# A change to a kernel

A Trainium2 kernel in raw Bass. Each change is traced through the code before it is run; then its result is given, and at the end why.

## The inputs

From the reference program:

~~~python
D_MODEL = 1024
BATCH = 1
SEQ = 512
DEPTH = 1
HEAD_DIM = 64
N_META = 16
BLOCK = 128
NEG_INF = -1e30
SWA_WINDOW = 128
SWA_Q_HEADS = 8
SWA_KV_HEADS = 2
SWA_GROUP = SWA_Q_HEADS // SWA_KV_HEADS
FOX_HEADS = 8
LRU_WIDTH = D_MODEL // 2
LRU_BLOCKS = 8
LRU_BLOCK_DIM = LRU_WIDTH // LRU_BLOCKS
CONV_WIDTH = 4
LRU_C = 8.0
REL_BUCKETS = 32
REL_MAX_DIST = 128
D_FF = ((-(-8 * D_MODEL // 3)) + 255) // 256 * 256
N_BRANCH = 3
SPLIT_SIZES = (
    SWA_Q_HEADS * HEAD_DIM,
    SWA_KV_HEADS * HEAD_DIM,
    SWA_KV_HEADS * HEAD_DIM,
    FOX_HEADS * HEAD_DIM,
    FOX_HEADS * HEAD_DIM,
    FOX_HEADS * HEAD_DIM,
    FOX_HEADS,
    LRU_WIDTH,
    LRU_WIDTH,
    N_BRANCH * D_MODEL,
)
IN_COLS = sum(SPLIT_SIZES)
M_HEADS = 4
M_HEAD_DIM = 128
M_WIDTH = M_HEADS * M_HEAD_DIM
CHUNK = 64
D_HEADS = 4
D_HEAD_DIM = 64
D_V_DIM = 2 * D_HEAD_DIM
D_WIDTH = D_HEADS * D_V_DIM
ROPE_THETA = 500000.0
ROPE_DIM = D_HEAD_DIM // 4
Q_BLOCK = 128
N_GROUPS = 4
TOP_K = 2
EPS = 1e-6
def setup_inputs(seed=0):
    out = dict(first_inputs(seed))
    for name, value in second_inputs(seed + 1).items():
        if name != "x":
            out[name + "_2"] = value
    return out
def setup_inputs(seed=0):
    import zlib
    import numpy as np
    out = dict(_drawn_inputs(seed))
    spreads = {}
    factors = {'norm_mix': 3.549,
     'swa_sinks': 64.0,
     'lru_b_r': 8.0,
     'lru_b_i': 8.0,
     'norm1_w_2': 4.739,
     'b_igate_2': 193.353,
     'conv_b_2': 52.608,
     'mlstm_norm_w_2': 18.208,
     'q_norm_w_2': 7.626,
     'k_norm_w_2': 8.0,
     'lam_q1_2': 50.616,
     'lam_k1_2': 50.544,
     'lam_q2_2': 8.0,
     'lam_k2_2': 6.194,
     'subln_w_2': 16.701,
     'b_rg_2': 20.962,
     'b_re_2': 26.088,
     'norm2_w_2': 4.766}
    for name, (base, spread) in spreads.items():
        noise = np.random.default_rng([zlib.crc32(name.encode()), seed]).standard_normal(out[name].shape)
        drawn = base * np.exp(spread * noise) if base else spread * noise
        out[name] = __import__('jax').numpy.asarray(drawn.astype(out[name].dtype))
    for name, factor in factors.items():
        out[name] = (out[name] * factor).astype(out[name].dtype)
    return out
~~~

## The kernel

This version passes the check below. Parts that the changes do not touch are left out, as marked.

~~~python
from contextlib import ExitStack
import numpy as np
import concourse.bass as bass
from concourse import mybir
F32 = mybir.dt.float32
F32R = mybir.dt.float32r
BF16 = mybir.dt.bfloat16
I32 = mybir.dt.int32
U32 = mybir.dt.uint32
ALU = mybir.AluOpType
ACT = mybir.ActivationFunctionType
AX_X = mybir.AxisListType.X
P = 128
D = 1024
KC = D // P
S = 512
M = 16
T = S + M
# ... lines 19 to 21 left out
C1 = W1 // P
FF = 2816
FC = FF // P
# ... lines 25 to 44 left out
CW = dict(ident=P, halves=P, rope_swap=P, dist_mask=SKEW, inv_freq=1, onehot=SKEW, strict=P, expert=NE,
# ... lines 46 to 52 left out
def constants():
    c = np.zeros((P, CTOT), np.float32)
    r = np.arange(P)
    c[:, CO["ident"]:CO["ident"] + P] = np.eye(P)
# ... lines 57 to 73 left out
    c[:, CO["ids"]:CO["ids"] + 4 * NB] = np.stack([ids // 32, ids % 32], axis=2).reshape(4 * NB, P).T
# ... lines 75 to 91 left out
    def __call__(self, ins, k=1):
# ... lines 93 to 96 left out
TOK = (slice(0, T // 2), slice(T // 2, T))
def plan_dense():
    slabs, groups, bank_of, uses = [], {}, {}, [0] * 8
    turn = [0]
    def slab(name, kind, outs, banks=4):
        n = len(slabs)
        gs = []
        for o in outs:
            if kind == "W" and name[0] == "ffo":
# ... lines 106 to 113 left out
        slabs.append(dict(name=name, kind=kind, outs=gs, n=n))
# ... lines 115 to 147 left out
    for i in range(FC // 2):
# ... lines 149 to 152 left out
    for i in range(FC // 2):
        slab(("ffo", i), "W", feat("ffo", 0, 8, False) if i == FC // 2 - 1 else [])
# ... lines 155 to 176 left out
for _s in SLABS:
    if _s["kind"] == "W":
# ... lines 179 to 183 left out
W_SLABS = [s for s in SLABS if s["kind"] == "W"]
# ... lines 185 to 205 left out
def softmax_units(kind, tiles):
    units = []
    for pair in range(4):
        for i in range(NB):
            own = M + P * (i + 1)
            first = 0 if kind == "fox" or i == 0 else own - BAND
# ... lines 212 to 214 left out
            for lo, hi in zip(cuts, cuts[1:]):
                for side in range(2):
                    h = 2 * pair + side if kind == "fox" else pair + 4 * side
                    half = slice(DH * side, DH * side + DH)
                    vcol = slice(DH * side, DH * side + DH)
                    if kind == "fox":
# ... lines 221 to 229 left out
                    keys = tiles["k"][half, pair, first:own] if kind == "fox" else tiles["k"][half, first:own]
                    units.append(dict(kind=kind, pair=pair, side=side, i=i, h=h, q=tiles["q"][half, pair, P * i:P * i + P],
                                      k=keys[:, lo:hi], L=hi - lo,
                                      mask=(own - P - lo) if kind == "fox" and hi == own - first else None,
                                      bias=bias[:, lo:hi], start=lo == 0, end=hi == own - first,
                                      values=[(o - lo, v) for o, v in values if lo <= o < hi]))
    return units
def shared_events():
    mean = dict(ms=1, root=1, rms=1)
    norm = dict(squared=KC, summed=KC, bc=1, **mean)
    split = dict(normed=KC, hi=KC, lo=KC)
    families = [
# ... lines 242 to 244 left out
        ("merge", [("m1", dict(oh=3 * C1, ol=3 * C1, merged=2 * KC, hi=KC, lo=KC)),
                   ("m2", dict(oh=2, ol=2, merged=KC, hi=KC, lo=KC))]),
    ]
    out = {}
    for family, stages in families:
        before = {}
        for tag, events in stages:
            for event, n in events.items():
                out[f"{tag}_{event}"] = (f"{family}_{event}", before.get(event, 0))
                before[event] = before.get(event, 0) + n
    for chain, events in CHAINS.items():
        n = 0
        for event, count in events:
            out[event] = (chain, n)
            n += count
# ... lines 260 to 266 stand in the diff
               ("lam_abs", 1), ("lru_cols", 1), ("cols_b", 1), ("stage_ready", 8), ("conv_ready", 4), ("cum_ready", 2), ("lru_psum_read", 4), ("lru_scanned", 4), ("lru_done", 4),
               ("ada_summed", 24), ("mod_ready", 1), ("lam_prod", 2), ("h_final", 8), ("if_cum", 1),
               ("if_guard", 1), ("if_negm", 1), ("angles", 1), ("router_scaled", 1), ("ml_h", 4), ("ml_gated", 4), ("qk_roped", 8), ("df_normed", 4),
# ... lines 270 to 280 stand in the diff
    ctx = ExitStack()
    with ctx:
        sems, shared = {}, dict(SHARED)
        def S_(name):
            name = shared.get(name, (name, 0))[0]
            if name not in sems:
                sems[name] = ctx.enter_context(nc.semaphore(name))
            return sems[name]
        def when(name, value):
            return S_(name), shared.get(name, (name, 0))[1] + value
        base = (nc.sbuf_base + 63) // 64 * 64
        KB = 1024
        def at(name, kb, shape, dt=F32):
# ... lines 294 to 308 left out
        AHt = at("AH", 26, [KC, T], F32R)
        ALt = at("AL", 42.5, [KC, T], F32R)
        AH, AL = AHt[:, :, M:], ALt[:, :, M:]
# ... lines 312 to 322 left out
        kf = at("kf", W0 + 24, [C1, T])
        OLs = [at(f"OL{b}", W0 + 8 * b, [C1, S], F32R) for b in range(3)]
        ka = at("ka", W0 + 32.25, [T])
# ... lines 326 to 332 left out
        xc = at("xc", Z0, [C1, T])
        cv = at("cv", Z0 + 8.25, [C1, T])
        la = at("la", Z0 + 16.5, [C1, T])
        fl4 = at("fl4", Z0 + 24.75, [4, T])
        bd = at("bd", Z0 + 33, [2, C1, P])
        cbias = at("cbias", Z0, [8, T])
# ... lines 339 to 343 left out
        vt = at("vt", Z0 + 50.75, [T])
# ... lines 345 to 347 left out
        FH = at("FH", W0, [FC, S], F32R)
        FL_ = at("FLo", W0 + 44, [FC, S], F32R)
# ... lines 350 to 423 left out
        psum = ctx.enter_context(nc.psum_tensor("psum", [P, 8 * 512], F32))[:]
        def bank(b, n=512, at_=0):
            return psum[:, 512 * b + at_:512 * b + at_ + n]
        def K(name, w=None):
            return cst[:, CO[name]:CO[name] + (w or CW[name])]
        ident = K("ident")
        wsq = small[:, 208:224].rearrange("p (n j) -> p n j", j=2)
        here = K("onehot", 2 * NB * NPAIR).rearrange("p (n j) -> p n j", j=NPAIR)
        rest3 = K("onehot", 256 + 2 * 2 * NB)[:, 256:].rearrange("p (c n) -> p c n", c=2)
        ids = K("ids").rearrange("p (n j) -> p n j", j=2)
        wr = K("dist_mask", KC * (NG + NE)).rearrange("p (k n) -> p k n", k=KC)
        ada_acc = [K("dist_mask", 256), K("onehot", 256)]
        vfm = [K("dist_mask", 256), K("onehot", 256)]
        def col(name, c=0, n=1):
# ... lines 438 to 443 stand in the diff
            k, i = name[0], name[1]
            def kview(w, n, nk=KC):
                return dst[:, 0:nk * n].rearrange("p (k n) -> p k n", k=nk), w.rearrange("(k p) n -> p k n", p=P)
            def cols(w, c0, n):
                return [kview(w[:, c0:c0 + n], n)]
            w1, w2 = a["w_in"][0], a["w_in_2"][0]
            if k == "qa":
                res = []
                for hh in range(2):
                    for j in range(2):
                        h = 4 * j + 2 * i + hh
                        d_ = dst[:, 0:KC * 256].rearrange("p (k n) -> p k n", k=KC)[:, :, P * hh + DH * j:P * hh + DH * j + DH]
# ... lines 456 to 501 left out
        for s in SLABS:
            if s["kind"] == "W":
# ... lines 504 to 526 left out
        fox = softmax_units("fox", dict(q=QO[:, 1], k=kf, v=vf, vm=vfm, bias=cbias))
# ... lines 528 to 573 left out
        extra_dmas = [
            (rel[0:32, 0:8], a["rel_bias_table"]),
            (sinkb[:, 0:8], a["swa_sinks"][0].partition_broadcast(P)),
# ... lines 577 to 579 left out
            (rb[:, 0:4], a["b_rg_2"][0].partition_broadcast(P)),
            (rb[:, 4:36], a["b_re_2"][0].partition_broadcast(P)),
# ... lines 582 to 622 left out
        def _(sp):
# ... lines 624 to 629 left out
            for s in SLABS:
                if s["kind"] == "A":
# ... lines 632 to 680 left out
        def _(pool):
            nc.gpsimd.memset(ones, 1.0).then_inc(S_("pool_set"), 1)
            nc.gpsimd.memset(maskb, 0.0).then_inc(S_("pool_set"), 1)
            nc.gpsimd.memset(bd, 0.0).then_inc(S_("pool_set"), 1)
            nc.gpsimd.memset(small[:, 255:256], EPS).then_inc(S_("pool_set"), 1)
            for dst, src in vec_dmas[len(ROWS_A):] + extra_dmas:
                pool.dma_start(dst, src).then_inc(S_("params"), 16)
            pool.wait_ge(*when("pool_set", 4))
            nc.gpsimd.affine_select(out=maskb, in_=maskb, compare_op=ALU.is_ge, fill=-NEG, base=0,
                                    pattern=[[-1, P]], channel_multiplier=1).then_inc(S_("pool_set"), 1)
            for g, w in enumerate(("lru_w_r", "lru_w_i")):
                for j in range(2):
                    pool.dma_start(bd[DH * j:DH * j + DH, g, :, DH * j:DH * j + DH],
                                   a[w][0].rearrange("(c j) i o -> j i c o", j=2)[j]).then_inc(S_("bd_landed"), 16)
            nc.gpsimd.memset(maskT, 0.0).then_inc(S_("pool_set"), 1)
# ... lines 696 to 701 stand in the diff
            pool.wait_ge(*when("ada_used", 24))
            for w, c0, n in ((a["w_rg_2"], 0, NG), (a["w_re_2"], NG, NE)):
                pool.dma_start(wr[:, :, c0:c0 + n], w[0].rearrange("(k p) n -> p k n", p=P)).then_inc(S_("router_landed"), 16)
            pool.wait_ge(*when("gs_rows", 1))
            for n in range(2):
                pool.dma_start(gs_dram[n].rearrange("(c p) -> c p", p=P), gsT[0:KC, P * n:P * n + P]).then_inc(S_("gs_written"), 16)
            pool.wait_ge(*when("gs_written", 32))
            for n, x in enumerate((gain8, shift8)):
                pool.dma_start(x, gs_dram[n].rearrange("(p k) -> p k", p=P)).then_inc(S_("gs_landed"), 16)
            def gather(t):
                if t >= 2:
                    pool.wait_ge(*when("tx_done", t - 1))
# ... lines 714 to 753 left out
        def _(act):
# ... lines 755 to 759 left out
            def feed(h):
                while fed[0] <= min(h, last_h):
# ... lines 762 to 767 left out
                    nc.scalar.activation(WH[:, fed[0] % HL, 0:w], raw[:, fed[0] % RAW, 0:w], ACT.Copy
# ... lines 769 to 791 left out
            nc.scalar.activation(identb, ident, ACT.Copy).then_inc(S_("identb_ready"), 1)
            feed(1)
            for u in range(2 * NB):
                t, half = u // 2, u % 2
                act.wait_ge(*when("xt_ready", u + 1))
                nc.scalar.activation(hT[:, 4 * half:4 * half + 4, P * t:P * t + P],
                                     bank(4 + u % 2).rearrange("p (k n) -> p k n", k=4), ACT.Copy
                                     ).then_inc(S_("xt_copied"), 1)
                act.wait_ge(*when("un_ready", u + 1))
                nc.scalar.activation(AH[:, 4 * half:4 * half + 4, P * t:P * t + P],
                                     utmp[:, u % 2, :].rearrange("p (k n) -> p k n", k=4), ACT.Copy
                                     ).then_inc(S_("uh_ready"), 1)
            act.wait_ge(*when("um_ready", 1))
            nc.scalar.activation(AHt[:, :, 0:M], utmp[:, 0, 0:KC * M].rearrange("p (k n) -> p k n", k=KC), ACT.Copy
                                 ).then_inc(S_("umh_ready"), 1)
            act.wait_ge(*when("lam_abs", 1))
            nc.scalar.activation(small[:, 36:40], small[:, 32:36], ACT.Exp, scale=-1.0).then_inc(S_("lam_exp"), 1)
            def copy_out(g, dst, src, scale=1.0, func=ACT.Copy):
                nc.scalar.activation(dst, src, func, scale=scale).then_inc(S_(f"bank_free{BANK[g][0]}"), 1)
            def lru_gates(c):
                act.wait_ge(*when("lru_cols", 1))
                act.wait_ge(*when("lru_mm", c + 1))
                r, g = psum[:, 2048:2048 + T], psum[:, 3072:3072 + T]
                link(nc.scalar.activation(r, r, ACT.Tanh, scale=0.5, bias=small[:, 8 + c:9 + c]))
                link(nc.scalar.activation(g, g, ACT.Tanh, scale=0.5, bias=small[:, 12 + c:13 + c]))
                ls = small[:, 4 + c:5 + c]
# ... lines 818 to 829 stand in the diff
                    split_outputs(2, QO[:, 0], [("mix_out", 7), ("dense_ready", GROUPS[done] + 1), ("m1_ol", 2 * C1)], C1 - 1)
                if at_ == FOX_OUT:
                    split_outputs(1, QO[:, 1], [("mix_out", 4), ("dense_ready", GROUPS[SLAB_OF[("branch", 0, 1)]["outs"][-1]] + 1),
                                                ("m1_ol", C1)])
                if at_ in t_at:
                    k = t_at[at_]
                    n = P * len(steps[k]["values"])
                    if k == 0:
                        act.wait_ge(*when("lru_done", C1))
                    act.wait_ge(*when("mix_pt", k + 1))
                    if k:
                        act.wait_ge(*when("mix_pv", k))
                    nc.scalar.activation(PT[:, :, 0:n], psum[:, 512 * 5:512 * 7].rearrange("p (m n) -> p m n", m=2)[:, :, 0:n], ACT.Copy
                                         ).then_inc(S_("mix_pt_copied"), 1)
                if at_ in qk_at and steps[qk_at[at_]]["end"]:
                    for n in (at_, at_ + 1):
# ... lines 846 to 851 left out
                        if parts[n]["kind"] == "swa":
# ... lines 853 to 855 left out
                if at_ in pv_at and steps[pv_at[at_]]["last"]:
                    w = steps[pv_at[at_]]
                    act.wait_ge(*when("mix_pv", pv_at[at_] + 1))
                    if w is steps[-1]:
                        nc.scalar.activation(OH[:, C1 - 1, :], bank(7), ACT.Copy).then_inc(S_("m1_oh"), 1)
                        return
                    nc.scalar.activation(QO[:, 1 if w["kind"] == "fox" else 0, w["pair"], :], bank(7), ACT.Copy
# ... lines 863 to 874 left out
            def norm_split(tag, shift):
                o = 52 if tag == "n_one" else 44
                root(tag, stat[:, o:o + 4], stat[:, o - 4:o])
                for n in range(KC):
                    act.wait_ge(*when(tag + "_normed", n + 1))
                    if shift is None:
                        ins = nc.scalar.activation(AH[:, n, :], nout[:, n % 2, :], ACT.Copy)
# ... lines 882 to 884 left out
            def split_outputs(b, src, needs, chunks=C1):
                for sem_name, value in needs:
                    act.wait_ge(*when(sem_name, value))
                for c in range(chunks):
                    nc.scalar.activation(OH[:, c, :], src[:, c, :], ACT.Copy).then_inc(S_("m1_oh"), 1)
            def split_outputs2(b, src, needs):
                for sem_name, value in needs:
                    act.wait_ge(*when(sem_name, value))
                nc.scalar.activation(OH2, src, ACT.Copy).then_inc(S_("m2_oh"), 1)
            def split_merged(tag, src, last_gate, n0):
                act.wait_ge(*when("dense_ready", GROUPS[SLAB_OF[last_gate]["outs"][-1]] + 1))
                for n in range(n0, n0 + 4):
                    merged_at(act, tag, (2 if tag == "m1" else 1) * KC + n)
                    nc.scalar.activation(AH[:, n, :], src(n), ACT.Copy, scale=0.5).then_inc(S_(tag + "_hi"), 1)
# ... lines 899 to 907 left out
            def gates_sums():
                act.wait_ge(*when("if_g", 1))
                link(nc.scalar.activation(ifr[0:4, 4, :], bank(6)[0:4], ACT.Copy))
                nc.scalar.activation(ifr[0:4, 2, :], bank(7)[0:4], ACT.Copy).then_inc(S_("if_g4"), 1)
            def gates_guard():
# ... lines 913 to 915 left out
                nc.scalar.activation(small[:, 80:96], bank(5, 16), ACT.Copy).then_inc(S_("if_ready"), 1)
# ... lines 917 to 952 left out
            def diff_pt_copy(n):
# ... lines 954 to 957 left out
                nc.scalar.activation(dPT[:, n % 2, 0:L], bank(6, L), ACT.Copy).then_inc(S_("df_pt_copied"), 1)
            def diff_out(h):
                act.wait_ge(*when("df_pv", 4 * h + 4))
                nc.scalar.activation(qkd[:, 0, h, :], bank(7), ACT.Copy).then_inc(S_("df_out"), 1)
# ... lines 962 to 992 left out
            def begin(s, split=True):
# ... lines 994 to 1006 left out
                if name == ("qf", 1):
                    for c in range(C1):
                        act.wait_ge(*when("lru_ratio", c + 1))
                        nc.scalar.activation(xc[:, c, :], xc[:, c, :], ACT.Sqrt).then_inc(S_("lru_sqrt"), 1)
                if name == ("ffg", 0):
                    norm_split("n_ffn", None)
                if name == ("if", 0):
                    final_squares(4, KC)
                    act.wait_ge(*when("n_fin_summed", KC))
                    nc.scalar.activation(nrst[0:2, :], bank(4)[0:2], ACT.Copy).then_inc(S_("n_fin_rows"), 1)
# ... lines 1017 to 1019 left out
                    nc.scalar.activation(small[:, 70:72], bank(6, 2), ACT.Exp).then_inc(S_("lam_exps"), 1)
                if name == ("gate", 0, 0, 0):
                    split_outputs(0, QO[:, 2], [("lru_done", C1)])
            def evacuate(s, gs):
                k = s["name"][0]
                for g in gs:
# ... lines 1026 to 1039 left out
                    elif k == "gate2":
# ... lines 1041 to 1044 left out
                        elif c >= 4:
                            act.wait_ge(*when("gs_written", 32))
# ... lines 1047 to 1059 left out
                    if k == "xc":
                        copy_out(g, xc[:, g[1], TOK[g[2]]], ready(g)[:, 0:T // 2])
                    elif k == "fl":
                        src = ready(g)
                        act.wait_ge(*when("params", PARAMS))
                        nc.scalar.activation(fl4[0:8, 0, TOK[g[2]]], src[0:8, 0:T // 2], ACT.Identity,
                                             bias=fbias[0:8, 0:1]).then_inc(S_(f"bank_free{BANK[g][0]}"), 1)
                        if g[2] == 1:
                            freed(act, ("fl", 0, 0))
                            freed(act, ("fl", 0, 1))
                            link(nc.scalar.activation(fl4[0:8, 1, :], fl4[0:8, 0, :], ACT.Abs))
                            link(nc.scalar.activation(fl4[0:8, 1, :], fl4[0:8, 1, :], ACT.Exp, scale=-1.0))
                            nc.scalar.activation(fl4[0:8, 1, :], fl4[0:8, 1, :], ACT.Ln, bias=1.0
# ... lines 1073 to 1075 left out
                    elif k == "kf":
                        copy_out(g, kf[:, g[1], TOK[g[2]]], ready(g)[:, 0:T // 2])
                    elif k == "kava":
                        copy_out(g, (ka if g[0] == "ka" else vt)[:, TOK[g[2]]], ready(g)[:, 0:T // 2])
# ... lines 1080 to 1084 left out
            def rows_copy(c):
                act.wait_ge(*when("x_major", c + 1))
                nc.scalar.activation(xtm[:, :, P * c:P * c + P], bank(6 + c % 2).rearrange("p (t n) -> p t n", t=NB), ACT.Copy
                                     ).then_inc(S_("xtm_copied"), 1)
            def end(s):
# ... lines 1090 to 1093 left out
                if k == "ffu":
                    for c in (2 * name[1], 2 * name[1] + 1):
                        freed(act, ("ffu", c))
                        nc.scalar.activation(FH[:, c, :], ftmp[:, c % 2, :], ACT.Copy).then_inc(S_("f_hi"), 1)
# ... lines 1098 to 1108 left out
                    for c in range(2):
                        freed(act, (k, 2 * name[1] + c))
                        c = 2 * name[1] + c + (C1 if k == "km" else 0)
                        x = qkm[:, c // C1, c % C1, :]
                        nc.scalar.activation(x, x, ACT.Silu).then_inc(S_("mconv_silu"), 1)
                if name == ("qm", 0):
                    gates_sums()
                if name == ("qm", 1):
                    gates_guard()
                if name == ("km", 0):
                    act.wait_ge(*when("angles", 1))
                    nc.scalar.activation(sin, ang[:, 0, :], ACT.Sin).then_inc(S_("sincos"), 1)
                    nc.scalar.activation(cos, ang[:, 1, :], ACT.Sin).then_inc(S_("sincos"), 1)
# ... lines 1122 to 1130 stand in the diff
                            begin(s, False)
                        evacuate(s, done)
                        if nth == 0:
                            feed(s["h"] + 1)
                        if last:
                            end(s)
                elif s["name"] == FLOW2[0][0]["name"]:
                    for at_, (s, nth, done, last) in enumerate(FLOW2):
                        mix2_piece(at_)
                        if nth == 0:
                            begin(s, False)
                        evacuate(s, done)
                        if nth == 0:
# ... lines 1144 to 1155 left out
            def h2_copy(t):
                nc.scalar.activation(h2t[t], xtm[:, t, :], ACT.Copy, scale=stat[:, 48 + t:49 + t]
# ... lines 1158 to 1167 left out
            nc.scalar.activation(g2row[:, 0:512], bank(2), ACT.Copy).then_inc(S_("g2_even"), 1)
            act.wait_ge(*when("gs_landed", 32))
# ... lines 1170 to 1176 left out
            def act_copy(t):
# ... lines 1178 to 1180 left out
                nc.scalar.activation(AT[:, t % 2, :], bank(2, 2 * P), ACT.Copy).then_inc(S_("at_ready"), 1)
# ... lines 1182 to 1197 left out
        def _(dve):
# ... lines 1199 to 1231 left out
            for u in range(2 * NB):
# ... lines 1233 to 1237 left out
                V.tensor_tensor(utmp[:, u % 2, :].rearrange("p (k n) -> p k n", k=4), bank(6 + u % 2).rearrange("p (k n) -> p k n", k=4),
                                col("norm_mix", 4 * half, 4).unsqueeze(2).to_broadcast([P, 4, P]), ALU.mult
# ... lines 1240 to 1247 left out
            V.tensor_tensor(um, bank(4, KC * M).rearrange("p (k n) -> p k n", k=KC),
                            col("norm_mix", 0, 8).unsqueeze(2).to_broadcast([P, KC, M]), ALU.mult).then_inc(S_("um_ready"), 1)
# ... lines 1250 to 1272 left out
            def lru_conv(c):
# ... lines 1274 to 1276 left out
                for i in (2, 1, 0):
                    o = 3 - i
                    ins = V.scalar_tensor_tensor(cv[:, c, o:], xc[:, c, 0:T - o], col("conv_w", 4 * i + c), cv[:, c, o:],
# ... lines 1280 to 1284 left out
            def lru_mix(c):
                r, g = psum[:, 2048:2048 + T], psum[:, 3072:3072 + T]
                dve.wait_ge(*when("lru_tanh", c + 1))
# ... lines 1288 to 1290 left out
                V.scalar_tensor_tensor(cv[:, c, :], g, 1.0, cv[:, c, :], ALU.add, ALU.mult).then_inc(S_("lru_psum_read"), 1)
            def lru_scan(c):
                dve.wait_ge(*when("lru_sqrt", c + 1))
                dve.wait_ge(*when("lru_psum_read", c + 1))
                link(V.tensor_tensor(cv[:, c, :], cv[:, c, :], xc[:, c, :], ALU.mult))
                V.tensor_tensor_scan(la[:, c, :], la[:, c, :], cv[:, c, :], 0.0, ALU.mult, ALU.add
                                     ).then_inc(S_("lru_scanned"), 1)
            def lru_out(c):
                freed(dve, ("yc", c))
                dve.wait_ge(*when("lru_scanned", c + 1))
                V.tensor_tensor(QO[:, 2, c, :], QO[:, 2, c, :], la[:, c, M:T], ALU.mult).then_inc(S_("lru_done"), 1)
# ... lines 1302 to 1352 left out
            def norm_lo(tag, n, shift):
                dve.wait_ge(*when(tag + "_hi", n + 1))
                hi = AH[:, n, :].bitcast(F32)
                if shift is None:
                    ins = V.tensor_tensor(AL[:, n, :], nout[:, n % 2, :], hi, ALU.subtract)
                else:
                    ins = V.scalar_tensor_tensor(AL[:, n, :], nout[:, n % 2, :], shift[:, n:n + 1], hi, ALU.add, ALU.subtract)
# ... lines 1360 to 1383 left out
            def running_max(h):
# ... lines 1385 to 1391 left out
                V.tensor_tensor(mMd[:, h % 2, :].rearrange("p (j n) -> p j n", j=NB), bank(6).rearrange("p (j n) -> p j n", j=NB),
                                maskT.unsqueeze(1).to_broadcast([P, NB, P]), ALU.add).then_inc(S_("ml_m"), 1)
# ... lines 1394 to 1497 left out
            def angles():
                dve.wait_ge(*when("pos_landed", 16))
# ... lines 1500 to 1524 left out
            def mix_piece(at_):
# ... lines 1526 to 1537 left out
                if weigh and parts[n]["end"]:
                    u = parts[n]
                    den, inv = stat[:, 20 + n % 4:22 + n % 4], stat[:, 28 + n % 4:30 + n % 4]
                    whole = (n, n + 1) if u["start"] else (n - 2, n - 1, n, n + 1)
                    dve.wait_ge(*when("mix_exp", n + 2))
                    if u["kind"] == "swa":
                        dve.wait_ge(*when("swa_sink", n + 2 - N_FOX))
                        link(V.tensor_tensor(den, den, stat[:, 24 + n % 4:26 + n % 4], ALU.add))
                    if not u["start"]:
                        link(V.tensor_tensor(den, den, stat[:, 20 + (n - 2) % 4:22 + (n - 2) % 4], ALU.add))
                    link(V.reciprocal(inv, den))
                    for m in whole:
                        p = Sb[:, m % 4, 0:parts[m]["L"]]
# ... lines 1551 to 1557 stand in the diff
                    if k >= 2:
                        dve.wait_ge(*when("mix_pt", k - 1))
                    for m in (n, n + 1):
                        u = parts[m]
                        dve.wait_ge(*when("mix_qk", m + 1))
                        start = 3e38 if u["kind"] == "fox" else sinkb[:, 8 + u["h"]:9 + u["h"]]
                        if not u["start"]:
                            start = stat[:, 16 + (m - 2) % 4:17 + (m - 2) % 4]
                            dve.wait_ge(*when("mix_scored", m - 1))
                        V.tensor_tensor_reduce(Sb[:, m % 4, 0:u["L"]], bank(2 + m % 3, u["L"]), u["bias"], 1.0, start, ALU.add, ALU.min,
                                               stat[:, 16 + m % 4:17 + m % 4]).then_inc(S_("mix_scored"), 1)
            def ada_sums(s):
                dve.wait_ge(*when(*landed[s["n"]]))
                i = s["a"]
                if i >= 2:
                    dve.wait_ge(*when("ada_used", i - 1))
# ... lines 1574 to 1589 left out
            def router_scale():
# ... lines 1591 to 1593 left out
                V.tensor_tensor(wr, wr, gain.unsqueeze(2).to_broadcast([P, KC, NG + NE]), ALU.mult).then_inc(S_("router_scaled"), 1)
            def modulation():
                dve.wait_ge(*when("ada_used", 24))
# ... lines 1597 to 1602 left out
                V.tensor_scalar(small[:, 112:116], col("subln_w_2").to_broadcast([P, 4]), 0.8, None, ALU.mult
# ... lines 1604 to 1611 left out
            def begin(s, split=True):
# ... lines 1613 to 1615 left out
                if after and after[0]["kind"] == "A":
                    if s["n"] > 1 and SLABS[s["n"] - 2]["kind"] == "A":
# ... lines 1618 to 1638 left out
                if name == ("if", 0):
                    two_norms()
                    V.scalar_tensor_tensor(gain, scale2, 1.0, col("norm2_w_2", 0, 8), ALU.add, ALU.mult).then_inc(S_("gain_two"), 1)
                    dve.wait_ge(*when("lam_exps", 1))
# ... lines 1643 to 1712 left out
            def end(s):
# ... lines 1714 to 1721 left out
                if name == ("kf", 0):
# ... lines 1723 to 1725 left out
                    link(V.tensor_scalar(fl4[0:8, 0, :], fl4[0:8, 0, :], 0.0, None, ALU.min))
                    link(V.tensor_tensor(fl4[0:8, 1, :], fl4[0:8, 0, :], fl4[0:8, 1, :], ALU.subtract))
                    link(V.memset(fl4[0:8, 0, :], 1.0))
                    V.tensor_tensor_scan(fl4[0:8, 2, :], fl4[0:8, 0, :], fl4[0:8, 1, :], 0.0, ALU.mult, ALU.add
                                         ).then_inc(S_("cum_ready"), 1)
                    V.tensor_scalar(sinkb[:, 8:16], sinkb[:, 0:8], -1.0, None, ALU.mult).then_inc(S_("cum_ready"), 1)
                    dve.wait_ge(*when("cum_ready", 2))
# ... lines 1733 to 1737 left out
                if k == "ffu":
                    for c in (2 * name[1], 2 * name[1] + 1):
                        dve.wait_ge(*when("f_hi", c + 1))
# ... lines 1741 to 1752 left out
            for s in SLABS:
                if s["kind"] == "A":
# ... lines 1755 to 1797 left out
            link(V.tensor_tensor(lg, bank(5, NB * (NG + NE)).rearrange("p (t n) -> p t n", t=NB),
                                 stat[:, 48:52].unsqueeze(2).to_broadcast([P, NB, NG + NE]), ALU.mult))
            link(V.tensor_tensor(lg, lg, rb.unsqueeze(1).to_broadcast([P, NB, NG + NE]), ALU.add))
            def best(x, idx, peak, found, cand):
                w = [P] + list(x.shape[1:])
                link(V.tensor_reduce(peak, x, AX_X, ALU.max))
                link(V.tensor_tensor(cand, x, peak.unsqueeze(2).to_broadcast(w), ALU.is_ge))
                link(V.tensor_tensor(cand, cand, idx.unsqueeze(1).to_broadcast(w), ALU.mult))
                link(V.tensor_reduce(first_, cand, AX_X, ALU.min))
                link(V.tensor_tensor(found, cand, first_.unsqueeze(2).to_broadcast(w), ALU.is_equal))
# ... lines 1808 to 1810 left out
            V.tensor_tensor(gd, gl, gmax.unsqueeze(2).to_broadcast([P, NB, NG]), ALU.subtract).then_inc(S_("group_gap"), 1)
            shape4 = [P, NB, NG, EPG]
            e4 = em.rearrange("p t (g j) -> p t g j", g=NG)
            gh4 = gh.unsqueeze(3).to_broadcast(shape4)
            link(V.tensor_scalar(gc, gh, -1.0, -LOST, ALU.add, ALU.mult))
            link(V.tensor_tensor(e4, lg[:, :, NG:].rearrange("p t (g j) -> p t g j", g=NG), gh4, ALU.mult))
            link(V.tensor_tensor(e4, e4, gc.unsqueeze(3).to_broadcast(shape4), ALU.add))
# ... lines 1818 to 1824 left out
            def chosen(dst, x):
                link(V.tensor_tensor(prod, ohs, x.to_broadcast(wide), ALU.mult))
# ... lines 1827 to 1832 left out
            def full_blocks(dst, x, limits):
                n = x.shape[1]
                link(V.tensor_tensor(steps7[:, 0:n, :], x.unsqueeze(2).to_broadcast([P, n, 7]),
                                     limits.unsqueeze(1).to_broadcast([P, n, 7]), ALU.is_ge))
# ... lines 1837 to 1860 left out
            V.tensor_tensor(inrow, iota.unsqueeze(1).to_broadcast([P, 2 * NB, P]), row.unsqueeze(2).to_broadcast([P, 2 * NB, P]),
# ... lines 1862 to 1864 left out
            link(V.tensor_tensor(here, iota[:, 0:NPAIR].unsqueeze(1).to_broadcast(at_pair),
                                 pair.unsqueeze(2).to_broadcast(at_pair), ALU.is_equal))
            V.tensor_tensor(inpair, here.unsqueeze(2).to_broadcast([P, 2 * NB, 2, NPAIR]),
                            ids.unsqueeze(3).to_broadcast([P, 2 * NB, 2, NPAIR]), ALU.mult).then_inc(S_("spots_ready"), 1)
            link(V.tensor_tensor(ovm, K("expert", NOV).unsqueeze(2).to_broadcast([P, NOV, NE]),
                                 incl.unsqueeze(1).to_broadcast([P, NOV, NE]), ALU.is_ge))
# ... lines 1871 to 1897 left out
            V.tensor_tensor(inpair3, here.unsqueeze(2).to_broadcast([P, 2 * NB, 3, NPAIR]),
                            parts3.unsqueeze(3).to_broadcast([P, 2 * NB, 3, NPAIR]), ALU.mult).then_inc(S_("choice_weights"), 1)
# ... lines 1900 to 1908 left out
            dve.wait_ge(*when("gs_landed", 32))
# ... lines 1910 to 1937 left out
        def _(pe):
# ... lines 1939 to 1948 left out
            def pieces(s):
# ... lines 1950 to 1966 left out
                for j, g in enumerate(s["outs"]):
                    dst = take(g)
                    meta = g[-1] == "meta"
                    if g[0] == "va":
                        if not meta:
                            freed(pe, ("vt", 0, 0))
                            freed(pe, ("vt", 0, 1))
                            for t in range(NB):
                                ins = nc.tensor.transpose(bank(BANK[g][0], P, P * t), vt[:, M + P * t:M + P * t + P], ident)
                        else:
                            ins = nc.tensor.transpose(dst[0:M, 0:P], vt[:, 0:M], ident)
# ... lines 1978 to 1980 left out
                    for c in range(nk):
# ... lines 1982 to 1992 left out
                        else:
                            o = P if g[0] == "vt" else (g[1] * P) % n
                            lh, ll = wh[:, c, o:o + P], wl[:, c, o:o + P]
                            if len(g) == 3:
                                ins = split3(dst[:, 0:T // 2], lh, ll, AHt[:, c, TOK[g[2]]], ALt[:, c, TOK[g[2]]], first, last)
# ... lines 1998 to 2007 left out
            def head_spread(tag, b):
                pe.wait_ge(*when(tag + "_rms", 1))
                for c in range(C1):
                    for t in range(NB):
                        ins = MM(bank(b + c, P, P * t), rms16[:, NB * c + t:NB * c + t + 1].to_broadcast([P, P]), ident,
# ... lines 2013 to 2021 left out
            def norm_pe(tag):
# ... lines 2023 to 2025 left out
                for t in range(NB):
                    ins = MM(bank(5, P, P * t), stat[:, 44 + t:45 + t].to_broadcast([P, P]), ident, start=True, stop=True)
                ins.then_inc(S_(tag + "_bc"), 1)
            def router_shift():
                pe.wait_ge(*when("router_landed", 32))
                for c in range(KC):
                    ins = MM(bank(6, NG + NE), shift2[:, c:c + 1].to_broadcast([P, P]), wr[:, c, :], start=c == 0, stop=c == KC - 1)
                ins.then_inc(S_("router_shift"), 1)
            def rows_of(c):
# ... lines 2035 to 2046 left out
                for t in range(NB):
                    ins = nc.tensor.transpose(bank(6 + c % 2, P, P * t), hT[:, c, P * t:P * t + P], ident)
                ins.then_inc(S_("x_major"), 1)
            def ada_columns(i):
# ... lines 2051 to 2053 left out
                ins.then_inc(S_("ada_used"), 1)
            def gates_rows():
                f8 = slice(0, 8)
                pe.wait_ge(*when("if_cum", 1))
                pe.wait_ge(*when("lam_exps", 1))
                MM(bank(6)[0:4], ident[f8, 0:4], ifr[f8, 0, :], start=True, stop=False)
                MM(bank(6)[0:4], ident[f8, 4:8], ifr[f8, 3, :], start=False, stop=True)
                MM(bank(7)[0:4], ident[f8, 4:8], ifr[f8, 3, :], start=True, stop=True).then_inc(S_("if_g"), 1)
            def gates_columns():
                pe.wait_ge(*when("if_g4", 1))
                for j in range(NB):
                    ins = nc.tensor.transpose(bank(5, 4, 4 * j), ifr[0:4, 4, P * j:P * j + P], ident[0:4, 0:4])
                ins.then_inc(S_("if_cols"), 1)
            def ml_spread(h):
# ... lines 2068 to 2073 left out
                sel = ident[0:4, h:h + 1].to_broadcast([4, P])
                MM(bank(6), sel, ifr[0:4, 5, :], start=True, stop=True).then_inc(S_("ml_bc"), 1)
            def ml_guard(h):
                pe.wait_ge(*(when("ml_h", h) if h else when("gs_rows", 1)))
                sel = ident[0:4, h:h + 1].to_broadcast([4, P])
# ... lines 2079 to 2106 left out
            def qk_spread(c):
# ... lines 2108 to 2111 left out
                for t in range(NB):
                    for j in range(2):
                        r1 = rms64[:, 2 * (NB * c + t) + j:2 * (NB * c + t) + j + 1].to_broadcast([P, DH])
                        ins = MM(bank(2 + c % 2, P, P * t)[DH * j:DH * j + DH], r1, ident, start=True, stop=True)
# ... lines 2116 to 2137 left out
            def diff_transposes(m):
# ... lines 2139 to 2141 left out
                for j in range(m % NB + 1):
                    ins = nc.tensor.transpose(bank(6, P, P * j), dP[:, m % 2, 0, P * j:P * j + P], ident)
# ... lines 2144 to 2153 left out
            def mix2_piece(at_):
# ... lines 2155 to 2173 left out
                c = at_ - ROPE_AT
                if 0 <= c < 8:
                    qk_spread(c)
                if 0 <= c - 1 < 8:
                    qk_swap(c - 1)
                n = at_ - DIFF_AT
                if 0 <= n < 4 * NB:
                    diff_scores(n)
                if 0 <= n - 2 < 4 * NB:
                    diff_transposes(n - 2)
                if 0 <= n - 3 < 4 * NB:
                    diff_values(n - 3)
                if at_ == DN_SUMS:
# ... lines 2187 to 2203 stand in the diff
            def mix_piece(at_):
# ... lines 2205 to 2211 stand in the diff
                        for b in range(2):
                            evacuated(b, ("gate", 0, 0, 0))
                    if n >= 2:
                        pe.wait_ge(*when("mix_scored", n - 1))
                    made = [MM(bank(2 + m % 3, parts[m]["L"]), parts[m]["q"], parts[m]["k"], start=True, stop=parts[m]["mask"] is None)
                            for m in (n, n + 1)]
                    o = parts[n]["mask"]
                    if o is not None:
                        made = [MM(bank(2 + m % 3, P, o), identb, maskb, start=False, stop=True) for m in (n, n + 1)]
                    for ins in made:
                        ins.then_inc(S_("mix_qk"), 1)
                if at_ in pv_at:
# ... lines 2224 to 2234 left out
                if at_ in t_at:
# ... lines 2236 to 2240 left out
                    for m in (n, n + 1):
                        for j, (lo, v) in enumerate(parts[m]["values"]):
                            ins = nc.tensor.transpose(bank(5 + m % 2, P, P * j), Sb[:, m % 4, lo:lo + P], ident)
# ... lines 2244 to 2256 left out
            nc.tensor.transpose(bank(7, na), rowsA[0:na], ident[0:na, 0:na]).then_inc(S_("col_mm"), 1)
            pe.wait_ge(*when("cols", 1))
            for u in range(2 * NB):
# ... lines 2260 to 2264 left out
                for j in range(4):
                    c = 4 * half + j
                    i1 = nc.tensor.transpose(bank(4 + u % 2, P, P * j), xin[:, t, P * c:P * c + P], ident)
                i1.then_inc(S_("xt_ready"), 1)
                for j in range(4):
                    c = 4 * half + j
                    i2 = nc.tensor.transpose(bank(6 + u % 2, P, P * j), xs[:, t, P * c:P * c + P], ident)
                i2.then_inc(S_("us_ready"), 1)
            pe.wait_ge(*when("xt_copied", 8))
            for c in range(KC):
                i1 = nc.tensor.transpose(bank(4, M, M * c), xms[0:M, P * c:P * c + P], ident[0:M, 0:M])
# ... lines 2276 to 2284 left out
            def ffn_out(s):
# ... lines 2286 to 2289 left out
                for c in range(KC):
# ... lines 2291 to 2294 left out
                    for j in range(2):
# ... lines 2296 to 2298 left out
                        ins = split3(bank(c), wh[:, j, P * c:P * c + P], wl[:, j, P * c:P * c + P], FH[:, kk, :], FL_[:, kk, :],
                                     kk == 0, kk == FC - 1)
                    if i == FC // 2 - 1:
                        ins.then_inc(S_("dense_ready"), 1)
                if i < FC // 2 - 1:
                    ins.then_inc(S_("ffo_used"), 1)
            def begin(s):
# ... lines 2306 to 2311 left out
                if name == ("if", 0):
# ... lines 2313 to 2319 left out
                    for t in range(NB):
                        ins = nc.tensor.transpose(bank(4, 2, 2 * t), nrst[0:2, P * t:P * t + P], ident[0:2, 0:2])
                    ins.then_inc(S_("n_fin_turned"), 1)
                    for tag, b, c0 in (("n_fin", 5, 44), ("n_one", 7, 56)):
                        pe.wait_ge(*when(tag + "_rms", 1))
                        for t in range(NB):
                            ins = MM(bank(b, P, P * t), stat[:, c0 + t:c0 + t + 1].to_broadcast([P, P]), ident, start=True, stop=True)
                        ins.then_inc(S_(tag + "_bc"), 1)
                    pe.wait_ge(*when("lam_prod", 2))
                    for j in range(2):
                        MM(bank(6, 1, j), small[0:DH, 68 + j:69 + j].to_broadcast([DH, P]), ones[0:DH, 0:1],
# ... lines 2331 to 2333 left out
            def end(s):
# ... lines 2335 to 2340 left out
                if name == ("km", 0):
                    pe.wait_ge(*when("gain_two", 1))
                    for n, x in enumerate((gain, shift2)):
                        ins = nc.tensor.transpose(bank(7, P, P * n)[0:KC], x, ident)
# ... lines 2345 to 2349 left out
                if name == ("xc", 0):
                    pe.wait_ge(*when("params", PARAMS))
                    nc.tensor.transpose(bank(5, nb), rowsB[0:nb], ident[0:nb, 0:nb]).then_inc(S_("col_b_mm"), 1)
                if name in LRU_AFTER:
                    c = LRU_AFTER.index(name)
                    pe.wait_ge(*when("stage_ready", 8))
                    pe.wait_ge(*when("bd_landed", 16 * 4))
                    pe.wait_ge(*when("conv_ready", c + 1))
                    if c:
                        pe.wait_ge(*when("lru_psum_read", c))
                    for g in range(2):
                        for lo, hi in ((0, 512), (512, T)):
                            ins = MM(psum[:, 2048 + 1024 * g + lo:2048 + 1024 * g + hi], bd[:, g, c, :], cv[:, c, lo:hi],
                                     start=True, stop=True)
                    ins.then_inc(S_("lru_mm"), 1)
            def distance_row(h):
                if h >= 2:
                    pe.wait_ge(*when("stage_ready", h - 1))
                MM(bank(6 + h % 2, SKEW), rel[0:32, h:h + 1].to_broadcast([32, P]), K("onehot")[0:32, :], start=True,
                   stop=True).then_inc(S_("dist_mm"), 1)
            for s in SLABS:
                if s["kind"] == "A":
                    pending.append(s["name"][1])
                elif s["name"] == DIST_FLOW[0][0]["name"]:
                    for at_, (s, nth, done, last) in enumerate(DIST_FLOW):
                        if at_ < 4:
                            distance_row(2 * at_)
                            distance_row(2 * at_ + 1)
                        if nth == 0:
                            begin(s)
                            piece = pieces(s)
                        next(piece)
                        if last:
# ... lines 2383 to 2391 stand in the diff
                            begin(s)
                            piece = pieces(s)
                        next(piece)
                        if last:
                            end(s)
                    pe.wait_ge(*when("mix_scored", N_PARTS))
                    pe.wait_ge(*when("mix_out", 7))
                elif s["name"] == FLOW2[0][0]["name"]:
                    for at_, (s, nth, done, last) in enumerate(FLOW2):
                        mix2_piece(at_)
                        if nth == 0:
                            begin(s)
                            piece = pieces(s)
# ... lines 2405 to 2427 left out
            for c in range(KC):
                ins = MM(bank(2 + c // 4, P, P * (c % 4)), gate2[:, c:c + 1].to_broadcast([P, P]), ident, start=True, stop=True)
# ... lines 2430 to 2445 left out
            def transpose_rows(t):
# ... lines 2447 to 2450 left out
                for j in range(KC):
                    ins = nc.tensor.transpose(bank(j // 4, P, P * (j % 4)), Xg[:, t % 2, j::KC], ident)
                ins.then_inc(S_("tx_done"), 1)
            def transpose_act(t):
# ... lines 2455 to 2457 left out
                for j in range(2):
                    ins = nc.tensor.transpose(bank(2, P, P * j), sA[:, t % 2, j::2], ident)
# ... lines 2460 to 2500 left out
def kernel(**inputs):
# ... lines 2502 to 2506 left out
    views = {name: nc.dram_tensor(name, value.shape, mybir.dt.from_np(value.dtype), kind="ExternalInput").ap()
             for name, value in arrays.items()}
    out = nc.dram_tensor("out", (1, S, D), F32, kind="ExternalOutput").ap()
# ... lines 2510 to 2512 left out
~~~

## The check

Each version is built for the chip and then run in the instruction-level simulator with its race detector on. The run must end, and the outputs must be finite and agree with the reference within bounds. A version can fail by a data race, a semaphore race, a deadlock, NaN or inf, wrong values, a read of memory that it has not written, or a refusal by the build. The simulator fills memory that was never written with NaN and refuses most reads of bytes that still belong to an earlier tile.

## Change 1, to the kernel above

~~~diff
--- before.py
+++ after.py
@@ -260,7 +260,7 @@
     return out
 CHAINS = dict(
     act_steps=[("rms1", 2), ("identb_ready", 1), ("xt_copied", 8), ("umh_ready", 1), ("lam_exp", 1), ("forget_ln", 1),
-               ("lru_tanh", 4), ("lru_sqrt", 4), ("cum_copied", 8), ("f_hi", FC), ("lam_exps", 1),
+               ("lru_tanh", 4), ("lru_sqrt", 4), ("f_hi", FC), ("lam_exps", 1),
                ("if_ln", 1), ("if_g4", 1), ("if_ready", 1), ("sincos", 2), ("ml_absden", 4), ("df_out", 4),
                ("xtm_copied", 8), ("h2t_copied", 4), ("choice_exp", 1), ("g2_even", 1)],
     dve_steps=[("xs_ready", 5), ("cols", 1), ("ul_ready", 8), ("um_ready", 1), ("uml_ready", 1),
@@ -270,11 +270,11 @@
                ("group_gap", 1), ("choice_gap", 1), ("choices", 1), ("spots_ready", 1),
                ("overflow_ready", 1), ("tokens_ready", 1), ("choice_weights", 1), ("g2_odd", 1)],
     pe_steps=[("col_mm", 1), ("us_ready", 8), ("um_mm", 1), ("col_b_mm", 1), ("dist_mm", 8),
-              ("lru_mm", 4), ("cum_rows", 8), ("ada_used", 24),
+              ("lru_mm", 4), ("ada_used", 24),
               ("ffo_used", 10), ("lam_sums", 2), ("if_g", 1), ("if_cols", 1), ("qk_swap", 8),
               ("x_major", 8), ("g2_mm", 1), ("spots_used", 1)],
     sp_moves=[("skew_written", 16), ("sbias_landed", 128)],
-    pool_moves=[("bd_landed", 64), ("pos_landed", 16), ("gs_written", 32), ("gs_landed", 32)],
+    pool_moves=[("bd_landed", 64), ("cum_stored", 16), ("cum_landed", 16), ("pos_landed", 16), ("gs_written", 32), ("gs_landed", 32)],
 )
 SHARED = shared_events()
 def build_program(nc, a, out):
@@ -438,6 +438,7 @@
             return pcol[:, COL[name] + c:COL[name] + c + n]
         h2_dram = nc.dram_tensor("h2_rows", (S, D), F32, kind="Internal").ap()
         gs_dram = nc.dram_tensor("gain_shift", (2, D), F32, kind="Internal").ap()
+        cum_dram = nc.dram_tensor("forget_sums", (8 * T,), F32, kind="Internal").ap()
         skew = nc.dram_tensor("skew", (P * 8 * SKEW,), F32, kind="Internal").ap()
         def slab_dmas(s, dst):
             name = s["name"]
@@ -696,6 +697,11 @@
             pool.wait_ge(*when("pool_set", 6))
             nc.gpsimd.affine_select(out=maskT, in_=maskT, compare_op=ALU.is_ge, fill=NEG, base=0,
                                     pattern=[[1, P]], channel_multiplier=-1).then_inc(S_("pool_set"), 1)
+            pool.wait_ge(*when("cum_ready", 2))
+            pool.dma_start(cum_dram.rearrange("(h t) -> h t", h=8), fl4[0:8, 2, :]).then_inc(S_("cum_stored"), 16)
+            pool.wait_ge(*when("cum_stored", 16))
+            pool.wait_ge(*when("lru_scanned", C1))
+            pool.dma_start(cbias.rearrange("p h t -> p (h t)"), cum_dram.partition_broadcast(P)).then_inc(S_("cum_landed"), 16)
             for n in range(KC):
                 freed(pool, ("ffo", n))
             pool.dma_start(posi, a["positions_2"][0].partition_broadcast(P)).then_inc(S_("pos_landed"), 16)
@@ -818,12 +824,6 @@
                 nc.scalar.activation(la[:, c, :], r, ACT.Exp, scale=ls, bias=ls).then_inc(S_("act_chain"), 1)
                 chain.n += 1
                 nc.scalar.activation(r, r, ACT.Tanh, scale=ls, bias=ls).then_inc(S_("lru_tanh"), 1)
-            def cum_copy(h):
-                if h == 0:
-                    act.wait_ge(*when("lru_scanned", C1))
-                act.wait_ge(*when("cum_rows", h + 1))
-                nc.scalar.activation(cbias[:, h, :], psum[:, 2048 + 1024 * (h % 2):2048 + 1024 * (h % 2) + T], ACT.Copy
-                                     ).then_inc(S_("cum_copied"), 1)
             def mix_piece(at_):
                 if at_ == SWA_OUT:
                     done = SLAB_OF[("branch", 1, 1)]["outs"][-1]
@@ -1122,9 +1122,6 @@
             for s in W_SLABS:
                 if s["name"] == MIX_FLOW[0][0]["name"]:
                     for at_, (s, nth, done, last) in enumerate(MIX_FLOW):
-                        if at_ < 4:
-                            cum_copy(2 * at_)
-                            cum_copy(2 * at_ + 1)
                         if MIX_AT <= at_ < MIX_AT + MIX_PIECES:
                             mix_piece(at_ - MIX_AT)
                         if nth == 0:
@@ -1551,7 +1548,7 @@
                         V.tensor_scalar(p, p, inv[:, m % 2:m % 2 + 1], None, ALU.mult).then_inc(S_("mix_p"), 1)
                 if not weigh:
                     if n == 0:
-                        dve.wait_ge(*when("cum_copied", 8))
+                        dve.wait_ge(*when("cum_landed", 16))
                         dve.wait_ge(*when("lru_done", C1))
                     if n == N_FOX:
                         dve.wait_ge(*when("sbias_landed", 16 * 8))
@@ -2187,17 +2184,6 @@
                     head_sums("dn", hsqd)
                 if at_ == DN_SPREAD:
                     head_spread("dn", 3)
-            def cum_rows(h):
-                if h == 0:
-                    pe.wait_ge(*when("cum_ready", 2))
-                    pe.wait_ge(*when("lru_psum_read", C1))
-                if h >= 2:
-                    pe.wait_ge(*when("cum_copied", h - 1))
-                for lo, hi in ((0, 512), (512, T)):
-                    o = 2048 + 1024 * (h % 2)
-                    ins = MM(psum[:, o + lo:o + hi], ident[0:8, h:h + 1].to_broadcast([8, P]), fl4[0:8, 2, lo:hi],
-                             start=True, stop=True)
-                ins.then_inc(S_("cum_rows"), 1)
             def evacuated(b, name):
                 h = SLAB_OF[name]["h"]
                 pe.wait_ge(*when(f"bank_free{b}", max(BANK[g][1] + 1 for s in W_SLABS[:h] for g in s["outs"] if BANK[g][0] == b)))
@@ -2205,7 +2191,7 @@
                 if at_ in qk_at:
                     n = at_
                     if n == 0:
-                        pe.wait_ge(*when("cum_copied", 8))
+                        pe.wait_ge(*when("lru_psum_read", C1))
                         for b in range(4):
                             evacuated(b, MIX_FLOW[0][0]["name"])
                     if n == N_FOX:
@@ -2383,9 +2369,6 @@
                             end(s)
                 elif s["name"] == MIX_FLOW[0][0]["name"]:
                     for at_, (s, nth, done, last) in enumerate(MIX_FLOW):
-                        if at_ < 4:
-                            cum_rows(2 * at_)
-                            cum_rows(2 * at_ + 1)
                         if MIX_AT <= at_ < MIX_AT + MIX_PIECES:
                             mix_piece(at_ - MIX_AT)
                         if nth == 0:
~~~

### Trace

1. The hunks in order.
 - `CHAINS`: `cum_copied` leaves `act_steps`, `cum_rows` leaves `pe_steps`, and `cum_stored` (16) and `cum_landed` (16) enter `pool_moves` between `bd_landed` and `pos_landed`.
 - A DRAM tensor `cum_dram` of 8*528 fp32 is added.
 - Pool gets a store of `fl4[0:8, 2, :]`, three waits and a broadcast load into `cbias`.
 - ACT loses `cum_copy` and its calls.
 - DVE waits for `cum_landed` 16 instead of `cum_copied` 8.
 - PE loses `cum_rows` and its calls, and waits for `lru_psum_read` C1 instead of `cum_copied` 8.

2. Shapes and legality. `fl4[0:8, 2, :]` is [8, 528] fp32, and the DRAM view "(h t) -> h t" with h=8 is [8, 528]. `cbias` is [128, 8, 528]; "p h t -> p (h t)" is contiguous, 4224 elements, and `cum_dram.partition_broadcast(P)` gives [128, 4224]. All are fp32, so there is no cast. The partition is dim 0 in both SBUF operands. These operands are sound.

3. Does `cbias` overwrite something live? It spans Z0 to Z0+16.5 KB, which is `xc` (Z0 to 8.25) plus `cv` (8.25 to 16.5). `la` starts at 16.5 and `fl4` at 24.75. The last printed users of `xc` and `cv` are in `lru_scan`: `cv*xc`, then the scan, which increments `lru_scanned`. Pool waits for `lru_scanned` C1 = 4. The PE reads of `cv` in `lru_mm` precede `lru_tanh`, then `lru_psum_read`, then the scan; the ACT Sqrt of `xc` precedes `lru_sqrt`, which the scan awaits. Closed for the printed users.

4. Who writes the store's source? The DVE scan into `fl4[0:8, 2, :]` increments `cum_ready`, and so does the sink scaling; Pool waits for 2. The DRAM bytes are written before they are read, because `pool.wait_ge(*when("cum_stored", 16))` stands between the two DMAs. The Trainium skill's DMA page states that a completion semaphore at its full count means the data has landed, and that queue order alone does not.

5. Do the PSUM banks keep their guard? The LRU tiles start at columns 2048 and 3072, so they occupy banks 4-5 and 6-7. Mix scores use `bank(2 + m % 3)`, that is 2, 3, 4; transposes use 5 and 6, and values use 7. `lru_mix` increments `lru_psum_read` at its last read of `g`, after `lru_tanh`. PE waits for all four, then `evacuated` covers banks 0 to 3. The banks are covered without the removed copies.

6. Which waits went with the removed blocks? ACT loses `lru_scanned` C1 and `cum_rows`; PE loses `cum_ready` 2 and `cum_copied`. DVE waits for `cum_landed` at n == 0, which implies `lru_scanned` and the finished store, and every `mix_scored` follows. `mix_exp` and the transposes follow the scores. ACT's k == 0 transposed copy still waits for `lru_done`. No printed reader of `cbias` other than the DVE reduce appears.

7. Can Pool deadlock? Its new waits name `cum_ready`, produced at the end of slab ("kf", 0), and `lru_scanned`, which needs `bd_landed`, issued by Pool earlier. The positions load that follows waits for `ffo` groups, later work than the mix. No cycle shows.

8. Now the semaphore arithmetic. `shared_events` gives the chain running offsets on the one semaphore `pool_moves`: `bd_landed` 0, `cum_stored` 64, `cum_landed` 80, `pos_landed` 96, `gs_written` 112, `gs_landed` 144. So PE's `pe.wait_ge(*when("bd_landed", 16 * 4))` is `pool_moves >= 64`. Pool's wait for the store is >= 80, and for the load DVE waits for >= 96. The wait for 80 needs all four block loads plus the store, 64 + 16, so it cannot pass early. The load is issued only after that, so the 96 is exact.

9. Can the wait for 64 be met by other increments? The four block loads each add 16. Pool does not wait for them: after issuing them come `memset(maskT)`, the `pool_set` 6 wait, `affine_select`, the `cum_ready` 2 wait, and the store. The store adds 16 more to the same semaphore. With three loads landed and the store done, the value is 48 + 16 = 64 while the fourth block of `bd` is absent. By the same skill page, DMAs from one queue are not ordered in completion, and two DMAs in flight on one semaphore can fill each other's count. The question is whether `cum_ready` 2 itself lies behind PE's first wait for 64.

10. The order from the printed lines. `cum_ready` comes from DVE's `end` of ("kf", 0), fed by `fl4` rows that ACT prepares up to `forget_ln`. In `dve_steps` the order is `conv_ready`, `cum_ready`, `lru_psum_read`; in `act_steps`, `forget_ln` precedes `lru_tanh`. PE's wait for `bd_landed` belongs to `lru_mm`, whose results reach ACT as `lru_tanh` and DVE as `lru_psum_read`. Both stand after `forget_ln` and `cum_ready` in the chains. Nothing printed before `cum_ready` consumes an `lru_mm` result. `conv_ready` needs no `bd`.

11. What is not printed: `LRU_AFTER`, and the first lines of the ("kf", 0) block. A PE increment issued after `lru_mm` and awaited there would close the question. The chain places the LRU consumers after `cum_ready`, so the printed lines give no such order.

12. Contrast with the old neighbour in the chain. Before the change the next `pool_moves` increment after `bd_landed` was the positions load, issued after `freed(pool, ("ffo", n))`; the FFN output groups come long after all four `lru_mm` on PE, so PE's waits for 64 lay behind. The new store moves that increment forward to the `cum_ready` point and takes the old order away.

13. Forecast. Data placement, values, PSUM guards and progress close. The remaining fault is the wait `pool_moves >= 64` on PE, which the store's 16 can help to meet, since Pool never waits for the block loads before it. In real time the block loads would land early and the numbers would come out right, but a race detector judges by order, not by time. A semaphore race is the likeliest first failure; an ordering in the left-out lines would let the version pass.

Verdict before the run: it fails with a semaphore race (chance of passing: 35 in 100).

### Result

The version failed with a semaphore race.

~~~text
SemaphoreRace: PE (I-6714) waits for semaphore $137 pool_moves >= 64, which can be met by Pool (I-939) (incremented it to 16), Pool (I-940) (incremented it to 32), Pool (I-941) (incremented it to 48), Pool (I-942) (incremented it to 64) and also by Pool (I-940) (incremented it to 32), Pool (I-941) (incremented it to 48), Pool (I-942) (incremented it to 64), Pool (I-949) (incremented it to 80): on hardware the wait may pass after either.
~~~

## Trying a fix

Step 9 found it: PE's `bd_landed` wait for 64 on `pool_moves` counts I-939 to I-942, but the store I-949 can replace I-939. Pool must see all four block loads landed before it issues that store.

~~~diff
--- before.py
+++ after.py
@@ -698,4 +698,5 @@
             nc.gpsimd.affine_select(out=maskT, in_=maskT, compare_op=ALU.is_ge, fill=NEG, base=0,
                                     pattern=[[1, P]], channel_multiplier=-1).then_inc(S_("pool_set"), 1)
+            pool.wait_ge(*when("bd_landed", 64))
             pool.wait_ge(*when("cum_ready", 2))
             pool.dma_start(cum_dram.rearrange("(h t) -> h t", h=8), fl4[0:8, 2, :]).then_inc(S_("cum_stored"), 16)
~~~

With the added wait, the store's increment is ordered after the four that PE counts, so it cannot replace one. The block loads are already issued and need nothing from later Pool work, so no cycle appears. The counts 80 and 96 stay exact, and no semaphore is added. The remaining risk is a fault hidden behind the first: a left-out writer that reuses `fl4` or `cbias`, or an order the removed ACT and PE waits supplied. Chance of passing: 80 in 100.

The patched version passed the check.

The run confirms that the added wait clears the race and that no second fault showed in the simulator; the patched version was not run on a chip. The patch cures the fault and keeps the whole change, giving up any overlap of the store with the block loads. "Pool must see all four block loads landed" is too strong: separate semaphores for the new DMAs would also keep the store's 16 out of PE's count.

## Why change 1 failed

The rule that decides the case: an increment that a wait for at least a count did not count is safe when it is ordered after the wait, or after the increments that the wait counted. The message shows a second set that meets PE's wait, so the store had neither order. Before the change, the next increment was the positions load, behind `freed(pool, ("ffo", n))`, which likely put it after the `lru_mm` waits.

A chip is exposed too: the Trainium skill's DMA page says DMAs in flight on one semaphore can fill each other's count, and one queue does not order completions. PE could then read a block of `bd` still at its memset zeros. Not run.

The trace in hindsight. The forecast was right, and step 9 decided it: "48 + 16 = 64 while the fourth block of `bd` is absent" is the kind of sum in the message's second set of increments, except that the load missing there is the first. Steps 8 and 12 supply the offsets and the likely old order.

Steps 10 to 12 rested partly on left-out lines: `LRU_AFTER` and the start of the ("kf", 0) block. The message settles that nothing there orders the store after PE's wait. Step 13's "the numbers would come out right" is a guess about timing, not run. The patched version keeps the store, the broadcast load and the moved waits, so in the simulator the doubts of steps 3, 5 and 7 close.

To carry over. When an increment is added to a semaphore shared by several events, take each wait for at least a count that does not count it. Check that the new increment is ordered either after that wait or after the increments that the wait counts; one of the two is enough.
